# A change to a kernel

A Trainium2 kernel in raw Bass. Each change is traced through the code before it is run; then its result is given, and at the end why.

## The inputs

From the reference program:

~~~python
D_MODEL = 1024
BATCH = 1
SEQ = 256
DEPTH = 2
N_MIXERS = 4
EPS = 1e-6
Q_BLOCK = 128
CHUNK = 128
MLA_HEADS = 8
MLA_NOPE = 128
MLA_ROPE = 64
MLA_V = 128
MLA_Q_LORA = 384
MLA_KV_LORA = 256
ROPE_THETA = 10000.0
DIFF_HEADS = 8
DIFF_HD = D_MODEL // (2 * DIFF_HEADS)
MLSTM_HEADS = 8
MLSTM_QK = D_MODEL // 2 // MLSTM_HEADS
MLSTM_V = D_MODEL // MLSTM_HEADS
RET_HEADS = D_MODEL // 256
RET_QK = 256
RET_V = 2 * D_MODEL // RET_HEADS
FFN_HIDDEN = 2816
CONV_W = 3
DEPTH_2 = 1
HEAD_DIM = 64
MOBA_HEADS = 8
MOBA_BLOCK = 256
MOBA_TOPK = 3
DSA_HEADS = 8
DSA_MAX_TOPK = 256
IDX_HEADS = 8
IDX_DIM = 64
N_GROUPS = 4
EXPERTS_PER_GROUP = 8
N_EXPERTS = N_GROUPS * EXPERTS_PER_GROUP
EXPERT_TOPK = 2
EXPERT_FF = 512
DISPATCH_BLOCK = 256
Q_CHUNK = 128
RMS_EPS = 1e-6
NEG = -1e30
MOBA_WIDTH = MOBA_HEADS * HEAD_DIM
DSA_WIDTH = DSA_HEADS * HEAD_DIM
IDX_SCALE = (IDX_HEADS * IDX_DIM) ** -0.5
IN_COLS = sum(IN_SIZES)
SPLIT_POINTS = tuple(int(v) for v in np.cumsum(IN_SIZES)[:-1])
def setup_inputs(seed=0):
    out = dict(first_inputs(seed))
    for name, value in second_inputs(seed + 1).items():
        if name != "x":
            out[name + "_2"] = value
    return out
def setup_inputs(seed=0):
    import zlib
    import numpy as np
    out = dict(_drawn_inputs(seed))
    spreads = {}
    factors = {'ffn_conv_b': 3.262,
     'diff_subln_g': 3.859,
     'g_mix_2': 4.96,
     'g_ffn_2': 4.033,
     'b_group_2': 8.0,
     'b_expert_2': 8.0,
     'g_final_2': 2.836}
    for name, (base, spread) in spreads.items():
        noise = np.random.default_rng([zlib.crc32(name.encode()), seed]).standard_normal(out[name].shape)
        drawn = base * np.exp(spread * noise) if base else spread * noise
        out[name] = __import__('jax').numpy.asarray(drawn.astype(out[name].dtype))
    for name, factor in factors.items():
        out[name] = (out[name] * factor).astype(out[name].dtype)
    return out
~~~

## The kernel

This version passes the check below. Parts that the changes do not touch are left out, as marked.

~~~python
from contextlib import ExitStack
import numpy as np
import concourse.bass as bass
from concourse import mybir
F32 = mybir.dt.float32
F32R = mybir.dt.float32r
I32 = mybir.dt.int32
ALU = mybir.AluOpType
ACT = mybir.ActivationFunctionType
AX = mybir.AxisListType.X
P = 128
S = 256
NT = S // P
D = 1024
KT = D // P
EPS = 1e-6
# ... lines 17 to 20 left out
DH = 8
HD = 64
HD_SCALE = float(HD) ** -0.5
F = 2816
FT = F // P
FM = FT // 2
# ... lines 27 to 34 left out
PIECE = 2048
# ... lines 36 to 39 left out
C_ID, C_TRI, C_ONE, C_ZERO, C_IOTA = 0, 128, 256, 384, 512
# ... lines 41 to 44 left out
C_END = C_SIN + NT * HD
# ... lines 46 to 78 left out
    G, g = {}, 0
# ... lines 80 to 92 left out
        G[name] = g
        g += n
    W, w = {}, 0
# ... lines 96 to 101 left out
        W[name] = w
        w += n
    return G, W
def build(nc, A, cst, out):
    G, W = plan()
    ctx = ExitStack()
    with ctx:
        def sb(name, shape, dt=F32):
            return ctx.enter_context(nc.sbuf_tensor(name, shape, dt))
        def sem(name):
            return ctx.enter_context(nc.semaphore(name))
        bank = [ctx.enter_context(nc.psum_tensor(f"bank{b}", [P, 512], F32)) for b in range(8)]
# ... lines 114 to 118 left out
        cs = sb("cs", [P, C_END])
# ... lines 120 to 122 left out
        gpre, gpost = sb("gpre", [P, D]), sb("gpost", [P, D])
# ... lines 124 to 127 left out
        xn = sb("xn", [P, NT, D])
        xh, xl = sb("xh", [P, KT, S], F32R), sb("xl", [P, KT, S], F32R)
        hh, hl = sb("hh", [P, 4, S], F32R), sb("hl", [P, 4, S], F32R)
        st = sb("st", [P, 64])
        att = sb("att", [P, 4, 2, 2, 2])
        room = sb("room", [P, 11648])
        def view(at, n):
            return room[:, at:at + n]
        def r3(ap, **k):
            return ap.rearrange("p (a b) -> p a b", **k)
        qT, kT = r3(view(0, 2048), b=S), r3(view(2048, 2048), b=S)
        vtok = r3(view(4096, 2048), b=D)
        otok = r3(view(6144, 2048), b=D)
# ... lines 141 to 148 left out
        def prob(hd, j, maps, t, k0=0, n=S):
# ... lines 150 to 176 left out
        xT = r3(view(8192, 2048), b=S)
        flag = sb("flag", [P, 1], I32)
        wi, top8 = sb("wi", [P, NT, 8]), sb("top8", [P, NT, 8])
        ss_o, rs_o = sb("ss_o", [P, 16]), sb("rs_o", [P, 16])
# ... lines 181 to 187 left out
        bank_full = [sem(f"bank_full{b}") for b in range(8)]
        bank_moved = [sem(f"bank_moved{b}") for b in range(8)]
        arrived = [sem(f"arrived{b}") for b in range(RING)]
        chunks_used = sem("chunks_used")
        piece_here = [sem(f"piece_here{b}") for b in range(RING)]
# ... lines 193 to 200 stand in the diff
        down_squares, down_ready = sem("down_squares"), sem("down_ready")
        roped = sem("roped")
        post_squares = sem("post_squares")
        neg_max, exped, probs = sem("neg_max"), sem("exped"), sem("probs")
        o_ready, scored, mixed_ready = sem("o_ready"), sem("scored"), sem("mixed_ready")
        lam_dots, lam_exps = sem("lam_dots"), sem("lam_exps")
        up_full, centre, conv_done = sem("up_full"), sem("centre"), sem("conv_done")
        conv_step, g_squared, g_inner, tanhed, g_half, hid_high, hid_ready = (
            sem(n) for n in ("conv_step", "g_squared", "g_inner", "tanhed", "g_half", "hid_high", "hid_ready"))
        params_set, ffn_full = sem("params_set"), sem("ffn_full")
        logits_max, logits_exp, mask_ready, flag_ready = (
            sem(n) for n in ("logits_max", "logits_exp", "mask_ready", "flag_ready"))
        sel_ready, selg_ready, xg_full, xg_ready, h1_full, h3_full, silu_ready, hidden_ready = (
            sem(n) for n in ("sel_ready", "selg_ready", "xg_full", "xg_ready", "h1_full", "h3_full",
                             "silu_ready", "hidden_ready"))
        hidT_full, hidT_ready, sgT_full, sgT_ready, y_full, y_ready, pos_step, moe_full = (
            sem(n) for n in ("hidT_full", "hidT_ready", "sgT_full", "sgT_ready", "y_full", "y_ready",
                             "pos_step", "moe_full"))
        out_ready, stored = sem("out_ready"), sem("stored")
        def full(eng, g):
            eng.wait_ge(bank_full[g % 8], g // 8 + 1)
        def moved(eng, g):
            eng.wait_ge(bank_moved[g % 8], g // 8 + 1)
# ... lines 224 to 227 left out
        def have(eng, c, turn):
            eng.wait_ge(arrived[c], 32 * turn + 32)
# ... lines 230 to 232 left out
        cos = r3(cs[:, C_COS:C_COS + NT * HD], b=HD)
        sin = r3(cs[:, C_SIN:C_SIN + NT * HD], b=HD)
        WIDTH = [PIECE] * W["end"]
# ... lines 236 to 241 stand in the diff
            def load(p, moves, turn=0):
                if p >= RING:
                    sp.wait_ge(low_ready, p - RING + 1 + RING * turn)
                for dst, src in moves:
                    sp.dma_start(dst, src).then_inc(piece_here[p % RING], 16)
# ... lines 247 to 253 left out
                    p += 1
            def rows_on(dst, src):
# ... lines 256 to 272 stand in the diff
            for l in range(2):
                for w in range(2):
                    rows_on(prow[44 * w:44 * w + 44, 2 * l, :], A["ffn_conv_w"][l, w])
# ... lines 276 to 281 left out
            sp.dma_start(lamp[:, :, :].rearrange("p a b -> p (a b)"),
                         A["diff_lambda"][0].rearrange("a b -> (a b)").partition_broadcast(P)).then_inc(s_gains, 16)
            sp.dma_start(br[:, 0:NG], A["b_group_2"][0].partition_broadcast(P)).then_inc(s_gains, 16)
            sp.dma_start(br[:, NG:], A["b_expert_2"][0].partition_broadcast(P)).then_inc(s_gains, 16)
            sp.dma_start(wr[:, :, 0:NG], A["w_group_2"][0].rearrange("(k p) n -> p k n", p=P)).then_inc(s_gains, 16)
            sp.dma_start(wr[:, :, NG:], A["w_expert_2"][0].rearrange("(k p) n -> p k n", p=P)).then_inc(s_gains, 16)
# ... lines 288 to 342 left out
            def pair(i, turn, first=False):
                for x, (name, k, n) in enumerate([("w1_2", KT, EF), ("w3_2", KT, EF), ("w2_2", 4, D)]):
                    for e in range(2):
# ... lines 346 to 348 left out
                        if not first:
                            sp.wait_ge(chunks_used, c + 1 + (turn - 1) * SLOTS)
                        elif c == 0:
                            sp.wait_ge(low_ready, W["end"])
                        elif c == 3:
                            sp.wait_ge(pieces_used, W["end"])
# ... lines 355 to 361 left out
            sp.wait_ge(flag_ready, 1)
# ... lines 363 to 367 left out
            sp.wait_ge(out_ready, NT)
            sp.dma_start(out[0].rearrange("(t p) d -> p t d", p=P), xn[:, :, :]).then_inc(stored, 16)
            sp.wait_ge(stored, 16)
        @block.gpsimd
        def _(pool):
            def lows(p, n=PIECE, turn=0):
                pool.wait_ge(high_ready, p + 1 + RING * turn)
# ... lines 375 to 389 left out
        def _(pe):
# ... lines 391 to 401 left out
            def product(out_, a, b, start, stop):
                first = pe.matmul(out_, a[0], b[0], start=start, stop=False)
                pe.matmul(out_, a[0], b[1], start=False, stop=False)
                return first, pe.matmul(out_, a[1], b[0], start=False, stop=stop)
            def transposes(g, blocks):
                b = begin(g)
                at = 0
                for n, src in enumerate(blocks):
                    rows, cols = src.shape[0], src.shape[1]
                    ins = pe.transpose(b[0:cols, at:at + rows], src, ident[0:rows, 0:rows])
                    if n == 0 and len(blocks) > 1:
                        behind(ins)
# ... lines 414 to 425 stand in the diff
                for ct in sorted(cols, key=lambda ct: group[ct]):
                    begin(group[ct])
                k0 = 0
                for n, ks in enumerate(k_counts):
                    p = p0 + n
                    pe.wait_ge(low_ready, p + 1)
                    w = parts(p, ks, sum(widths))
                    for ct in sorted(cols, key=lambda ct: group[ct]):
# ... lines 434 to 439 stand in the diff
                                                 k0 + k == 0, n == len(k_counts) - 1 and k == ks - 1)
                            behind(first)
# ... lines 442 to 444 left out
                    k0 += ks
            def by_feature(g, ws, x, kt):
# ... lines 447 to 452 stand in the diff
                end(ins, g)
            def square_out(name, p0, x):
                by_token(G[name], p0, x, [2] * (x[0].shape[1] // 2), [512, 512], order=lambda c, t: 2 * t + c)
            def attention(base, heads, maps, q_of, k_of, values, by_tokens, ready):
                sc, tr, ou, _ = attention_groups(base, heads, maps)
                for g in ready:
                    moved(pe, g)
                for s in range(heads + 3):
                    if s < heads:
                        for j in range(maps):
                            b = begin(sc[s, j])
                            for t in range(NT):
                                qs, ks = q_of(s, j), k_of(s, j)
                                for n in range(len(qs)):
                                    ins = pe.matmul(b[:, t * S:t * S + S], qs[n][:, t * P:t * P + P], ks[n],
                                                    start=n == 0, stop=n == len(qs) - 1)
                                    if t == 0:
                                        behind(ins)
                            end(ins, sc[s, j])
                    if 2 <= s < heads + 2:
                        hd = s - 2
                        pe.wait_ge(probs, att_done[0] + hd + 1)
                        b = begin(tr[hd])
                        for k in range(NT):
                            for t in range(NT):
                                ins = pe.transpose(b[:, k * S + t * P:k * S + t * P + P],
                                                   prob(hd, 0, maps, t, k * P, P), ident)
                        end(ins, tr[hd])
                    if s >= 3:
                        hd = s - 3
                        moved(pe, tr[hd])
                        b = begin(ou[hd])
                        if by_tokens:
                            for t in range(NT):
                                for k in range(NT):
                                    ins = pe.matmul(b[:, t * P:t * P + P], pT[:, hd % 2, k, t * P:t * P + P],
                                                    values(hd, k), start=k == 0, stop=k == NT - 1)
                        else:
                            v = [values(hd, k) for k in range(NT)]
                            m = v[0].shape[1]
                            at = 64 * (hd % 2) if m == 64 else 0
                            for k in range(NT):
                                ins = pe.matmul(b[at:at + m, 0:S], v[k], pT[:, hd % 2, k, :],
                                                start=k == 0, stop=k == NT - 1)
                        end(ins, ou[hd])
                att_done[0] += heads
# ... lines 499 to 502 left out
            X = (xh, xl)
            pe.wait_ge(s_const, 16)
# ... lines 505 to 554 left out
            pe.wait_ge(s_rows, 9 * 16)
# ... lines 556 to 560 left out
            def ffn(l):
                b = W[f"ffn{l}"]
                n0 = l * FT
                def up(p, j, turn=0):
                    pe.wait_ge(low_ready, p + 1 + RING * turn)
# ... lines 566 to 571 stand in the diff
                    ins.then_inc(up_full, 1)
                    owed[0] += 1
                def down(p, j, n, turn=0, start=False, stop=False):
                    pe.wait_ge(low_ready, p + 1 + RING * turn)
                    w = parts(p, 2, D)
                    for x in range(2):
                        pe.wait_ge(hid_ready, n + (n0 + 1 + x))
                        for t in range(NT):
                            for hf in range(2):
                                first, ins = product(bank[4 + 2 * t + hf][:, :],
                                                     [y[:, (j + x) % 4, t * P:t * P + P] for y in (hh, hl)],
# ... lines 583 to 590 stand in the diff
                for m in range(1, 3):
                    up(b + 3 * m - 1, 2 * m)
# ... lines 593 to 603 left out
            for n in range(8):
                pe.wait_ge(low_ready, W["qk"] + n + 1)
# ... lines 606 to 656 left out
            def halves(ap):
# ... lines 658 to 667 left out
            for t in range(NT):
                pe.wait_ge(mixed_ready, t + 1)
                for q in range(2):
                    transposes(G["mix_t"] + 2 * t + q, [siga[:, t, P * k:P * k + P] for k in range(4 * q, 4 * q + 4)])
            for g in range(4):
                moved(pe, G["mix_t"] + g)
# ... lines 674 to 682 stand in the diff
            b = begin(G["pos"])
            tri, one, zero = (cs[:, c:c + P] for c in (C_TRI, C_ONE, C_ZERO))
# ... lines 685 to 776 left out
        def _(act):
            ready = [0]
            def high_of(p, n=PIECE, turn=0):
                act.wait_ge(piece_here[p % RING], 32 * (p // RING + 1) + 32 * turn)
                if p >= PARTS:
                    act.wait_ge(pieces_used, p - PARTS + 1 + RING * turn)
                act.activation(high[:, p % PARTS, 0:n], raw[:, p % RING, 0:n], ACT.Copy).then_inc(high_ready, 1)
            def split(last):
                while ready[0] <= min(last, W["end"] - 1):
                    high_of(ready[0], WIDTH[ready[0]])
                    ready[0] += 1
            def squares(dst, src, junk, done):
                act.activation(junk, src, ACT.Square, accum_out=dst).then_inc(done, 1)
# ... lines 790 to 796 stand in the diff
            def copy(g, dst, src, func=ACT.Copy):
                full(act, g)
                act.activation(dst, src, func).then_inc(bank_moved[g % 8], 1)
# ... lines 800 to 822 stand in the diff
                for s in range(heads + 3):
                    c = s % 2
                    if s < heads:
                        act.wait_ge(neg_max, heads_done[0] + s + 1)
                        if maps == 2 and s >= 2:
                            full(act, tr[s - 2])
                        for j in range(maps):
                            for t in range(NT):
                                src = sc_sb[:, c, j, t, :] if biased else bank[sc[s, 0] % 8][:, t * S:t * S + S]
                                ins = act.activation(prob(s, j, maps, t), src, ACT.Exp,
                                                     bias=att[:, 1, c, j, t:t + 1], scale=scale,
                                                     accum_out=att[:, 2, c, j, t:t + 1])
                                if biased:
                                    ins.then_inc(exped, 1)
                                elif t == NT - 1:
                                    ins.then_inc(bank_moved[sc[s, 0] % 8], 1)
                    if 2 <= s < heads + 2:
                        g = tr[s - 2]
                        copy(g, pT[:, s % 2].rearrange("p k q -> p (k q)"), bank[g % 8][:, :])
# ... lines 842 to 850 stand in the diff
                squares(st[:, 6 + t:7 + t], bank[(G["mla_down"] + t) % 8][:, 0:QL], view(6144 + QL * t, QL), down_squares)
            split(W["uq"] + 1)
            for t in range(NT):
# ... lines 854 to 861 stand in the diff
                copy(g, view(512 * x, 512), bank[g % 8][:, :])
            for n in range(2):
                split(W["ukv"] + n + 2)
# ... lines 865 to 876 left out
            def tile(n, b, par):
                act.wait_ge(up_full, 1 + n)
                for a in range(2):
                    act.activation(fbuf[b][a], bank[b][:, a * S:a * S + S], ACT.Identity,
                                   bias=par(3, a), scale=par(1, a)).then_inc(centre, 1)
                act.wait_ge(conv_done, 1 + n)
                act.activation(fbuf[b][2], fbuf[b][0], ACT.Square, scale=0.044715 ** 0.5).then_inc(g_squared, 1)
                act.wait_ge(g_inner, 1 + n)
                act.activation(fbuf[b][5], fbuf[b][3], ACT.Tanh, scale=(2 / np.pi) ** 0.5).then_inc(tanhed, 1)
            def ffn(l):
                b = W[f"ffn{l}"]
                n0 = l * FT
# ... lines 889 to 918 stand in the diff
                split(W["v"] + 2 * hf + 3)
                for t in range(NT):
# ... lines 921 to 939 stand in the diff
            split(W["qa"] + 3)
            for t in range(NT):
# ... lines 942 to 959 left out
            for a, name, sig in [("a", "moba_att", siga), ("b", "dsa_att", sigb)]:
# ... lines 961 to 965 left out
                split(W["g" + a] + 6)
                def output(g, hd, b):
                    at = 64 * (hd % 2)
# ... lines 969 to 979 stand in the diff
            def pair(n):
                act.wait_ge(h1_full, 1 + n)
# ... lines 982 to 984 left out
                for hf in range(2):
                    act.wait_ge(y_full, 2 * n + (1 + hf))
                    act.activation(ysb[:, 512 * hf:512 * hf + 512], bank[1 + hf][:, :], ACT.Copy).then_inc(y_ready, 1)
# ... lines 988 to 996 left out
        def _(dve):
            steps = [0]
            def link(ins):
                steps[0] += 1
                ins.then_inc(vec, 1)
# ... lines 1002 to 1013 stand in the diff
            def blocks(ap, n):
                return ap[:, 0:n * P].rearrange("p (a b) -> p a b", b=P)
            x_parts = [0]
            def low_part(g, low_, high_, src, scale=None):
                x_parts[0] += 1
                dve.wait_ge(x_high, x_parts[0])
                if scale is None:
                    ins = dve.tensor_tensor(low_, src, high_, ALU.subtract)
# ... lines 1022 to 1062 stand in the diff
                    last = rotations["last"]
                    dve.wait_ge(last, rotations[last.name])
                rotations[done.name] = rotations.get(done.name, 0) + 1
                rotations["last"] = done
                src = bank[g % 8][:, off:off + nh * HD].rearrange("p (h two d) -> p h two d", two=2, d=32)
# ... lines 1068 to 1076 left out
                if dst is None:
                    dve.tensor_tensor(rr[:, t, 0:nh * HD], rt[:, 0, 0:nh * HD], rt[:, 1, 0:nh * HD],
                                      ALU.add).then_inc(roped, 1)
                else:
                    a, b = (rt[:, y, 0:HD].unsqueeze(1).to_broadcast([P, 2, HD]) for y in range(2))
                    dve.tensor_tensor(dst, a, b, ALU.add).then_inc(done, 1)
            exps_done = [0]
            def attention(base, heads, maps, scale, bias=None, output=None):
                sc, tr, ou, _ = attention_groups(base, heads, maps)
                for s in range(heads + 3):
                    if s < heads:
                        c = s % 2
                        for j in range(maps):
                            g = sc[s, j]
                            full(dve, g)
                            src = bank[g % 8][:, :].rearrange("p (t k) -> p t k", t=NT)
                            if bias:
                                ap, factor = bias(s)
                                dve.scalar_tensor_tensor(sc_sb[:, c, j], ap, factor, src, ALU.mult,
                                                         ALU.add).then_inc(bank_moved[g % 8], 1)
                                moved(dve, g)
                                src = sc_sb[:, c, j]
                            link(dve.tensor_reduce(att[:, 0, c, j, :], src, AX, ALU.max))
                        dve.tensor_scalar(att[:, 1, c, 0:maps, :], att[:, 0, c, 0:maps, :], -scale, None,
                                          ALU.mult).then_inc(neg_max, 1)
                    if 1 <= s <= heads:
                        hd, c = s - 1, (s - 1) % 2
                        if bias:
                            exps_done[0] += NT * maps
                            dve.wait_ge(exped, exps_done[0])
                        else:
                            moved(dve, sc[hd, 0])
                        link(dve.reciprocal(att[:, 3, c, 0:maps, :], att[:, 2, c, 0:maps, :]))
                        if maps == 2:
                            link(dve.tensor_scalar(att[:, 3, c, 1, :], att[:, 3, c, 1, :], st[:, 14:15], None, ALU.mult))
                            for t in range(NT):
                                p1 = prob(hd, 1, maps, t)
                                ins = dve.tensor_scalar(p1, p1, att[:, 3, c, 1, t:t + 1], None, ALU.mult)
                            link(ins)
                        for t in range(NT):
                            p0, r0 = prob(hd, 0, maps, t), att[:, 3, c, 0, t:t + 1]
                            if maps == 2:
                                ins = dve.scalar_tensor_tensor(p0, p0, r0, prob(hd, 1, maps, t), ALU.mult, ALU.add)
                            else:
                                ins = dve.tensor_scalar(p0, p0, r0, None, ALU.mult)
# ... lines 1122 to 1129 stand in the diff
            dve.wait_ge(s_mla, 32)
            for t in range(NT):
                dve.scalar_tensor_tensor(cqn[:, t, :], bank[(g + t) % 8][:, 0:QL], st[:, 20 + t:21 + t],
                                         gpost[:, 0:QL], ALU.mult, ALU.mult).then_inc(bank_moved[(g + t) % 8], 1)
            dve.wait_ge(down_squares, 4)
            rsqrt(st[:, 22:24], st[:, 8:10], 2, 1.0 / KVL)
            for t in range(NT):
# ... lines 1137 to 1143 stand in the diff
                dve.tensor_copy(krT[:, t * P:t * P + P], bank[g % 8][:, 2 * P:3 * P])
                x = [y[:, 3:5, t * P:t * P + P] for y in (xl, xh)]
                low_part(g, x[0], x[1], blocks(bank[g % 8], 2))
# ... lines 1147 to 1163 left out
            def tile(n, b, par):
# ... lines 1165 to 1176 left out
                dve.scalar_tensor_tensor(fbuf[b][3], fbuf[b][2], 1.0, x[0], ALU.add, ALU.mult).then_inc(g_inner, 1)
                dve.wait_ge(tanhed, n + 1)
                dve.scalar_tensor_tensor(fbuf[b][2], fbuf[b][5], 1.0, x[0], ALU.add, ALU.mult).then_inc(g_half, 1)
# ... lines 1180 to 1196 left out
            dve.wait_ge(s_gains, 5 * 16)
# ... lines 1198 to 1200 left out
            dve.tensor_reduce(st[:, 10:12], lp, AX, ALU.add).then_inc(lam_dots, 1)
            dve.wait_ge(lam_exps, 1)
            link(dve.tensor_tensor(st[:, 14:15], st[:, 12:13], st[:, 13:14], ALU.subtract))
            link(dve.tensor_scalar(st[:, 14:15], st[:, 14:15], LAM_INIT, -1.0, ALU.add, ALU.mult))
            link(dve.tensor_scalar(st[:, 15:16], subT[:, :], 1.0 - LAM_INIT, None, ALU.mult))
# ... lines 1206 to 1223 stand in the diff
            ffn(1)
            post(3, range(4, 8), None)
            x_transposed("x4", 4)
# ... lines 1227 to 1285 left out
            for g in [*range(G["pa"], G["pa"] + 4), *range(G["pb"], G["pb"] + 4)]:
                moved(dve, g)
# ... lines 1288 to 1294 stand in the diff
                    full(dve, g)
                    x = h[:, t, 512 * hf:512 * hf + 512]
                    dve.tensor_tensor(x, x, bank[g % 8][:, :], ALU.add).then_inc(bank_moved[g % 8], 1)
                moved(dve, G["hyb_o"] + 2 * t + 1)
# ... lines 1299 to 1305 stand in the diff
                g = G["router"] + t
                full(dve, g)
                dve.tensor_tensor(lg[:, t, :], bank[g % 8][:, 0:NG + NE], br[:, :], ALU.add).then_inc(bank_moved[g % 8], 1)
# ... lines 1309 to 1356 left out
            dve.tensor_reduce(st[:, 25:26], bank[g % 8][:, 2 * NE:3 * NE], AX, ALU.max).then_inc(bank_moved[g % 8], 1)
            moved(dve, g)
            dve.tensor_scalar(flag[:, :], st[:, 25:26], CAP + 0.5, None, ALU.is_gt).then_inc(flag_ready, 1)
# ... lines 1360 to 1366 left out
            def take(n):
                dve.wait_ge(xg_full, 1 + n)
                for q in range(2):
                    dve.tensor_copy(XgT[:, 4 * q:4 * q + 4, :], blocks(bank[2 + q], 4)).then_inc(xg_ready, 1)
# ... lines 1371 to 1414 left out
def kernel(**inputs):
# ... lines 1416 to 1424 left out
    cst = nc.dram_tensor("constants", (P, C_END), F32, kind="ExternalInput").ap()
# ... lines 1426 to 1429 left out
~~~

## The check

Each version is built for the chip and then run in the instruction-level simulator with its race detector on. The run must end, and the outputs must be finite and agree with the reference within bounds. A version can fail by a data race, a semaphore race, a deadlock, NaN or inf, wrong values, a read of memory that it has not written, or a refusal by the build. The simulator fills memory that was never written with NaN and refuses most reads of bytes that still belong to an earlier tile.

## Change 1, to the kernel above

~~~diff
--- before.py
+++ after.py
@@ -193,8 +193,8 @@
         high_ready, low_ready, pieces_used = sem("high_ready"), sem("low_ready"), sem("pieces_used")
         x_high = sem("x_high")
         gpre_here, gpost_here = sem("gpre_here"), sem("gpost_here")
-        s_const, s_rows, s_x, s_gains, s_mla = (
-            sem(n) for n in ("s_const", "s_rows", "s_x", "s_gains", "s_mla"))
+        s_const, s_tables, s_rows, s_x, s_gains, s_mla = (
+            sem(n) for n in ("s_const", "s_tables", "s_rows", "s_x", "s_gains", "s_mla"))
         vec = sem("vec")
         h_ready, h_squares = sem("h_ready"), sem("h_squares")
         xn_ready = sem("xn_ready")
@@ -236,6 +236,9 @@
         for name, widths in [("dq", [5 * QL, 3 * QL]), ("dkv", [6 * (KVL + MR), 2 * (KVL + MR)]),
                              ("uq", [3 * 384] * 4), ("ki", [8 * 72])]:
             WIDTH[W[name]:W[name] + len(widths)] = widths
+        TILES = [(t, 0) for t in range(NT)]
+        TILE_HALVES = [(t, q) for t in range(NT) for q in range(2)]
+        HALVES = [(t, q) for q in range(2) for t in range(NT)]
         block = ctx.enter_context(nc.Block())
         @block.sync
         def _(sp):
@@ -256,17 +259,19 @@
                 sp.dma_start(dst, src.rearrange("(r m) -> r m", m=P)).then_inc(s_rows, 16)
             def pre_gains(n, src):
                 if n:
-                    sp.wait_ge(xn_ready, 2 * n)
+                    sp.wait_ge(xn_ready, 4 * n)
                 sp.dma_start(gpre[:, :], src.partition_broadcast(P)).then_inc(gpre_here, 16)
             def post_gains(n, src):
                 sp.wait_ge(*((h_ready, 2 * n) if n else (down_ready, 2)))
                 sp.dma_start(gpost[:, :], src.partition_broadcast(P)).then_inc(gpost_here, 16)
-            sp.dma_start(h[:, :, :], A["x"][0].rearrange("(t p) d -> p t d", p=P)).then_inc(s_x, 16)
-            sp.dma_start(cs[:, :], cst).then_inc(s_const, 16)
+            for t in range(NT):
+                sp.dma_start(h[:, t, :], A["x"][0, t * P:t * P + P, :]).then_inc(s_x, 16)
             pre_gains(0, A["norm_g"][0, 0])
+            sp.dma_start(cs[:, C_ID:C_ID + P], cst[:, C_ID:C_ID + P]).then_inc(s_const, 16)
             two = [(0, 4, 0, 512), (4, 4, 0, 512)]
             weights(W["dq"], A["mla_w_dq"][0], [(0, 5, 0, QL), (5, 3, 0, QL)])
             weights(W["dkv"], A["mla_w_dkv"][0], [(0, 6, 0, KVL + MR), (6, 2, 0, KVL + MR)])
+            sp.dma_start(cs[:, P:], cst[:, P:]).then_inc(s_tables, 16)
             sp.dma_start(gpost[:, 0:QL], A["mla_q_norm_g"][0].partition_broadcast(P)).then_inc(s_mla, 16)
             sp.dma_start(gpost[:, QL:QL + KVL], A["mla_kv_norm_g"][0].partition_broadcast(P)).then_inc(s_mla, 16)
             weights(W["uq"], A["mla_w_uq"][0], [(0, 3, 384 * n, 384) for n in range(4)])
@@ -414,12 +419,18 @@
                     at += rows
                 end(ins, g)
             def x_transposed(name, site):
-                for t in range(NT):
-                    pe.wait_ge(xn_ready, 2 * site + t + 1)
-                    for q in range(2):
-                        transposes(G[name] + 2 * t + q, [xn[:, t, P * k:P * k + P] for k in range(4 * q, 4 * q + 4)])
-                for g in range(4):
-                    moved(pe, G[name] + g)
+                for q in range(2):
+                    for t in range(NT):
+                        pe.wait_ge(xn_ready, 4 * site + 2 * q + t + 1)
+                        transposes(G[name] + 2 * q + t, [xn[:, t, P * k:P * k + P] for k in range(4 * q, 4 * q + 4)])
+                for t in range(NT):
+                    moved(pe, G[name] + t)
+                late.extend([G[name] + 2, G[name] + 3])
+            late = []
+            def k_tile(k):
+                if k == 4:
+                    while late:
+                        moved(pe, late.pop(0))
             def by_token(g0, p0, x, k_counts, widths, order=None):
                 cols = [(c, t) for c in range(len(widths)) for t in range(NT)]
                 group = {ct: g0 + (order(*ct) if order else n) for n, ct in enumerate(cols)}
@@ -434,6 +445,7 @@
                         c, t = ct
                         at = sum(widths[:c])
                         for k in range(ks):
+                            k_tile(k0 + k)
                             first, ins = product(bank[group[ct] % 8][:, 0:widths[c]],
                                                  [y[:, k0 + k, t * P:t * P + P] for y in x],
                                                  [y[:, k, at:at + widths[c]] for y in w],
@@ -447,6 +459,7 @@
                 b = begin(g)
                 for n, w in enumerate(ws):
                     for k in range(kt):
+                        k_tile(k)
                         first, ins = product(b[:, n * S:n * S + S], [y[:, k] for y in w], [y[:, k, :] for y in x],
                                              k == 0, k == kt - 1)
                         behind(first)
@@ -566,6 +579,7 @@
                     w = [y[:, p % PARTS, :].rearrange("p (k a n) -> p k a n", a=2, n=P) for y in (high, low)]
                     for a in range(2):
                         for k in range(KT):
+                            k_tile(k)
                             first, ins = product(bank[j % 4][:, a * S:a * S + S], [y[:, k, a, :] for y in w],
                                                  [y[:, k, :] for y in X], k == 0, k == KT - 1)
                             behind(first)
@@ -583,8 +597,8 @@
                                                      [y[:, x, 512 * hf:512 * hf + 512] for y in w],
                                                      start and x == 0, stop and x == 1)
                                 behind(first)
-                    if stop:
-                        ins.then_inc(ffn_full, 1)
+                                if stop and x == 1:
+                                    ins.then_inc(ffn_full, 1)
                     owed[0] += 1
                 up(b, 0)
                 up(b + 1, 1)
@@ -674,9 +688,11 @@
             square_out("hyb_o", W["wout"], X)
             x_transposed("x5", 5)
             pe.wait_ge(s_gains, 16 * 5)
+            pe.wait_ge(s_tables, 16)
             for t in range(NT):
                 b = begin(G["router"] + t)
                 for k in range(KT):
+                    k_tile(k)
                     ins = pe.matmul(b[:, 0:NG + NE], xT[:, k, t * P:t * P + P], wr[:, k, :], start=k == 0, stop=k == KT - 1)
                 end(ins, G["router"] + t)
             pe.wait_ge(mask_ready, 1)
@@ -790,7 +806,7 @@
             def h_sums(site):
                 for t in range(NT):
                     if site == 0:
-                        act.wait_ge(s_x, 16)
+                        act.wait_ge(s_x, 32)
                     else:
                         act.wait_ge(h_ready, 2 * (site - 1) + t + 1)
                     squares(st[:, t:t + 1], h[:, t, :], xn[:, t, :], h_squares)
@@ -800,23 +816,21 @@
             def high_part(g, dst, src, scale=1.0):
                 full(act, g)
                 act.activation(dst, src, ACT.Copy, scale=scale).then_inc(x_high, 1)
-            def high_tiles(name, first, n, halves=2, scale=1.0):
-                for t in range(NT):
-                    for q in range(halves):
-                        g = G[name] + halves * t + q
-                        high_part(g, xh[:, first + n * q:first + n * q + n, t * P:t * P + P],
-                                  bank[g % 8][:, 0:n * P].rearrange("p (a b) -> p a b", b=P), scale)
+            def high_tiles(name, order, n, first=0, scale=1.0):
+                for x, (t, q) in enumerate(order):
+                    g = G[name] + x
+                    high_part(g, xh[:, first + n * q:first + n * q + n, t * P:t * P + P],
+                              bank[g % 8][:, 0:n * P].rearrange("p (a b) -> p a b", b=P), scale)
             def tiles(g, dst, t, n):
                 copy(g, dst[:, 0:n, t * P:t * P + P], bank[g % 8][:, 0:n * P].rearrange("p (a b) -> p a b", b=P))
             def out_sums(banks):
                 for n, (b, wait) in enumerate(banks):
                     wait(act)
-                    squares(st[:, 2 + n:3 + n], bank[b][:, :], xn[:, n // 2, 512 * (n % 2):512 * (n % 2) + 512],
-                            post_squares)
+                    squares(st[:, 2 + n:3 + n], bank[b][:, :], view(6400 + 512 * n, 512), post_squares)
             def group_banks(g0):
                 return [((g0 + n) % 8, lambda e, g=g0 + n: full(e, g)) for n in range(4)]
             def ffn_banks(l):
-                return [(4 + n, lambda e: e.wait_ge(ffn_full, l + 1)) for n in range(4)]
+                return [(4 + n, lambda e, n=n: e.wait_ge(ffn_full, 4 * l + n + 1)) for n in range(4)]
             heads_done = [0]
             def attention(base, heads, maps, scale, biased, output):
                 sc, tr, ou, _ = attention_groups(base, heads, maps)
@@ -842,9 +856,9 @@
                     if s >= 3:
                         output(ou[s - 3], s - 3, bank[ou[s - 3] % 8])
                 heads_done[0] += heads
+            h_sums(0)
             split(1)
-            h_sums(0)
-            high_tiles("x0", 0, 4)
+            high_tiles("x0", HALVES, 4)
             split(W["dkv"] + 1)
             for t in range(NT):
                 full(act, G["mla_down"] + t)
@@ -854,8 +868,8 @@
                 full(act, G["mla_down"] + 2 + t)
                 squares(st[:, 8 + t:9 + t], bank[(G["mla_down"] + 2 + t) % 8][:, 0:KVL],
                         view(6144 + 2 * QL + KVL * t, KVL), down_squares)
-            high_tiles("mla_t", 0, 3, 1)
-            high_tiles("mla_t2", 3, 2, 1)
+            high_tiles("mla_t", TILES, 3)
+            high_tiles("mla_t2", TILES, 2, first=3)
             for x in range(4):
                 split(W["uq"] + x + 2)
                 g = G["mla_qn"] + x
@@ -889,30 +903,29 @@
                 for m in range(3):
                     for x in range(2):
                         j = 2 * m + x
-                        split(b + 3 * m + 1 + x)
+                        split(b + 3 * m + 2 + x)
                         tile(n0 + j, j % 4, lambda w, a: convT[:, l, w, a, j:j + 1])
-                    split(b + 3 * m + 3)
+                    split(b + 3 * m + 4)
                 with act.Fori(0, 4) as i:
                     for s in range(2):
                         for x in range(2):
-                            high_of(b + 10 + 3 * s + x, turn=i)
+                            high_of(b + 11 + 3 * s + x, turn=i)
                             if s == 0 and x == 0:
                                 act.wait_ge(params_set, i + (4 * l + 1))
                             j = 2 * s + x
                             tile(4 * i + (n0 + 6 + j), (6 + j) % 4, lambda w, a: cpar[:, w, a, j:j + 1])
-                        high_of(b + 12 + 3 * s, turn=i)
-                ready[0] = b + 3 * FM + 1
-                split(b + 3 * FM + 1)
+                        high_of(b + 13 + 3 * s, turn=i)
+                ready[0] = b + 3 * FM + 2
             h_sums(1)
-            high_tiles("x1", 0, 4)
+            high_tiles("x1", HALVES, 4)
             ffn(0)
             out_sums(ffn_banks(0))
             h_sums(2)
-            high_tiles("x2", 0, 4)
+            high_tiles("x2", HALVES, 4)
             act.wait_ge(lam_dots, 1)
             act.activation(st[:, 12:14], st[:, 10:12], ACT.Exp).then_inc(lam_exps, 1)
             for x in range(8):
-                split(W["qk"] + x + 2)
+                split(W["qk"] + x + 3)
                 g = G["diff_q"] + x
                 copy(g, view(512 * x, 512), bank[g % 8][:, :])
             for hf in range(2):
@@ -921,19 +934,23 @@
                     g = G["diff_v"] + 2 * hf + t
                     copy(g, vtok[:, t, 512 * hf:512 * hf + 512], bank[g % 8][:, :])
             split(W["v"] + 6)
-            attention(G["diff_att"], DH, 2, HD_SCALE, True,
-                      lambda g, hd, b: copy(g, otok[:, :, P * hd:P * hd + P],
-                                            b[:, 0:S].rearrange("p (t d) -> p t d", t=NT)))
+            def head_out(g, hd, b):
+                full(act, g)
+                for t in range(NT):
+                    act.activation(xl[:, hd, t * P:t * P + P], b[:, t * P:t * P + P], ACT.Square,
+                                   accum_out=ss_o[:, 8 * t + hd:8 * t + hd + 1])
+                copy(g, otok[:, :, P * hd:P * hd + P], b[:, 0:S].rearrange("p (t d) -> p t d", t=NT))
+            attention(G["diff_att"], DH, 2, HD_SCALE, True, head_out)
             act.wait_ge(o_ready, 1)
-            high_tiles("diff_t", 0, 4, scale=st[:, 15:16])
+            high_tiles("diff_t", TILE_HALVES, 4, scale=st[:, 15:16])
             split(W["diff_wo"] + 5)
             out_sums(group_banks(G["diff_o"]))
             h_sums(3)
-            high_tiles("x3", 0, 4)
+            high_tiles("x3", HALVES, 4)
             ffn(1)
             out_sums(ffn_banks(1))
             h_sums(4)
-            high_tiles("x4", 0, 4)
+            high_tiles("x4", HALVES, 4)
             split(W["ki"] + 2)
             for t in range(NT):
                 tiles(G["qi_t"] + t, qiT, t, 4)
@@ -969,11 +986,11 @@
                     high_part(g, hh[at:at + 64, hd // 2, :], b[at:at + 64, 0:S])
                 attention(G[name], 8, 1, HD_SCALE, True, output)
                 split(W["p" + a] + 3)
-            high_tiles("mix_t", 0, 4)
+            high_tiles("mix_t", TILE_HALVES, 4)
             split(W["end"])
             h_sums(5)
             for t in range(NT):
-                tiles(G["x5"] + 2 * t, xT, t, 4)
+                tiles(G["x5"] + t, xT, t, 4)
             for n in range(2):
                 act.wait_ge(logits_max, n + 1)
                 act.activation(r_exp[n], r_dif[n], ACT.Exp).then_inc(logits_exp, 1)
@@ -1002,12 +1019,21 @@
                 dve.wait_ge(vec, steps[0])
             def rsqrt(dst, src, n, scale):
                 v, a = st[:, 32:32 + n], st[:, 48:48 + n]
+                if n == 2:
+                    v2 = st[:, 34:36]
+                    dve.tensor_scalar(v2, src, -0.5 * scale, -0.5 * EPS, ALU.mult, ALU.add)
                 link(dve.tensor_scalar(v, src, scale, EPS, ALU.mult, ALU.add))
                 link(dve.tensor_scalar(a.bitcast(I32), v.bitcast(I32), 1, None, ALU.arith_shift_right))
                 link(dve.tensor_scalar(dst.bitcast(I32), a.bitcast(I32), -1, 0x5f3759df, ALU.mult, ALU.add))
                 for _ in range(3):
-                    link(dve.tensor_tensor(a, dst, dst, ALU.mult))
-                    link(dve.scalar_tensor_tensor(a, a, -0.5, v, ALU.mult, ALU.mult))
+                    if n == 2:
+                        for c in range(2):
+                            y = dst[:, c:c + 1]
+                            ins = dve.tensor_scalar(a[:, c:c + 1], y, y, v2[:, c:c + 1], ALU.mult, ALU.mult)
+                        link(ins)
+                    else:
+                        link(dve.tensor_tensor(a, dst, dst, ALU.mult))
+                        link(dve.scalar_tensor_tensor(a, a, -0.5, v, ALU.mult, ALU.mult))
                     link(dve.scalar_tensor_tensor(dst, a, 1.5, dst, ALU.add, ALU.mult))
             def spread(ap, *shape):
                 return ap.unsqueeze(len(ap.shape)).to_broadcast([P, *shape])
@@ -1022,41 +1048,40 @@
                 else:
                     ins = dve.scalar_tensor_tensor(low_, src, scale, high_, ALU.mult, ALU.subtract)
                 ins.then_inc(bank_moved[g % 8], 1)
-            def low_tiles(name, first, n, halves=2, scale=None):
-                for t in range(NT):
-                    for q in range(halves):
-                        g = G[name] + halves * t + q
-                        x = [y[:, first + n * q:first + n * q + n, t * P:t * P + P] for y in (xl, xh)]
-                        low_part(g, x[0], x[1], blocks(bank[g % 8], n), scale)
+            def low_tiles(name, order, n, first=0, scale=None):
+                for i, (t, q) in enumerate(order):
+                    g = G[name] + i
+                    x = [y[:, first + n * q:first + n * q + n, t * P:t * P + P] for y in (xl, xh)]
+                    low_part(g, x[0], x[1], blocks(bank[g % 8], n), scale)
             def normed(site):
                 dve.wait_ge(h_squares, 2 * site + 2)
                 rsqrt(st[:, 16:18], st[:, 0:2], 2, 1.0 / D)
                 dve.wait_ge(gpre_here, 16 * (site + 1))
-                for t in range(NT):
-                    dve.scalar_tensor_tensor(xn[:, t, :], h[:, t, :], st[:, 16 + t:17 + t], gpre[:, :],
+                for t, q in HALVES:
+                    x = slice(512 * q, 512 * q + 512)
+                    dve.scalar_tensor_tensor(xn[:, t, x], h[:, t, x], st[:, 16 + t:17 + t], gpre[:, x],
                                              ALU.mult, ALU.mult).then_inc(xn_ready, 1)
             def x_transposed(name, site):
                 normed(site)
-                low_tiles(name, 0, 4)
+                low_tiles(name, HALVES, 4)
             def post(site, banks, ring_groups):
-                dve.wait_ge(post_squares, 4 * site + 4)
-                link(dve.tensor_tensor(st[:, 18:20], st[:, 2:6].rearrange("p (t h) -> p t h", h=2)[:, :, 0],
-                                       st[:, 2:6].rearrange("p (t h) -> p t h", h=2)[:, :, 1], ALU.add))
-                rsqrt(st[:, 16:18], st[:, 18:20], 2, 1.0 / D)
                 dve.wait_ge(gpost_here, 16 * (site + 1))
                 for n, b in enumerate(banks):
                     t, hf = divmod(n, 2)
-                    ins = dve.scalar_tensor_tensor(xn[:, t, 512 * hf:512 * hf + 512], bank[b][:, :], st[:, 16 + t:17 + t],
-                                                   gpost[:, 512 * hf:512 * hf + 512], ALU.mult, ALU.mult)
+                    dve.wait_ge(post_squares, 4 * site + n + 1)
+                    ins = dve.tensor_tensor(xn[:, t, 512 * hf:512 * hf + 512], bank[b][:, :],
+                                            gpost[:, 512 * hf:512 * hf + 512], ALU.mult)
                     ins.then_inc(bank_moved[b] if ring_groups else vec, 1)
-                if ring_groups:
-                    for g in ring_groups:
-                        moved(dve, g)
-                else:
+                if not ring_groups:
                     steps[0] += 4
-                    dve.wait_ge(vec, steps[0])
-                for t in range(NT):
-                    dve.tensor_tensor(h[:, t, :], h[:, t, :], xn[:, t, :], ALU.add).then_inc(h_ready, 1)
+                sums = st[:, 2:6].rearrange("p (t h) -> p t h", h=2)
+                link(dve.tensor_tensor(st[:, 18:20], sums[:, :, 0], sums[:, :, 1], ALU.add))
+                rsqrt(st[:, 16:18], st[:, 18:20], 2, 1.0 / D)
+                for g in ring_groups or []:
+                    moved(dve, g)
+                for t in range(NT):
+                    dve.scalar_tensor_tensor(h[:, t, :], xn[:, t, :], st[:, 16 + t:17 + t], h[:, t, :],
+                                             ALU.mult, ALU.add).then_inc(h_ready, 1)
             rotations = {}
             def rope(g, t, nh, dst=None, done=roped, off=0):
                 if rotations:
@@ -1122,8 +1147,8 @@
                         ins.then_inc(probs, 1)
                     if s >= 3 and output:
                         output(ou[s - 3], s - 3, bank[ou[s - 3] % 8])
-            dve.wait_ge(s_const, 16)
             x_transposed("x0", 0)
+            dve.wait_ge(s_tables, 16)
             g = G["mla_down"]
             dve.wait_ge(down_squares, 2)
             rsqrt(st[:, 20:22], st[:, 6:8], 2, 1.0 / QL)
@@ -1137,7 +1162,7 @@
                 dve.scalar_tensor_tensor(ckvn[:, t, :], bank[(g + 2 + t) % 8][:, 0:KVL], st[:, 22 + t:23 + t],
                                          gpost[:, QL:QL + KVL], ALU.mult, ALU.mult)
                 rope(g + 2 + t, t, 1, krr[:, t, :].rearrange("p (a b) -> p a b", a=2), down_ready, off=KVL)
-            low_tiles("mla_t", 0, 3, 1)
+            low_tiles("mla_t", TILES, 3)
             for t in range(NT):
                 g = G["mla_t2"] + t
                 dve.wait_ge(x_high, x_parts[0] + 1)
@@ -1206,18 +1231,11 @@
             attention(G["diff_att"], DH, 2, HD_SCALE, lambda s: (dist, -(2.0 ** -(s + 1.0)) / HD_SCALE))
             for hd in range(DH):
                 moved(dve, attention_groups(G["diff_att"], DH, 2)[2][hd])
-            sq = r3(view(0, NT * D), b=D)
-            for t in range(NT):
-                ins = dve.tensor_tensor(sq[:, t], otok[:, t], otok[:, t], ALU.mult)
-            link(ins)
-            for t in range(NT):
-                ins = dve.tensor_reduce(ss_o[:, 8 * t:8 * t + 8], sq[:, t].rearrange("p (h d) -> p h d", d=P), AX, ALU.add)
-            link(ins)
             rsqrt(rs_o[:, 0:16], ss_o[:, 0:16], 16, 1.0 / P)
             for t in range(NT):
                 o3 = otok[:, t].rearrange("p (h d) -> p h d", d=P)
                 dve.tensor_tensor(o3, o3, spread(rs_o[:, 8 * t:8 * t + 8], 8, P), ALU.mult).then_inc(o_ready, 1)
-            low_tiles("diff_t", 0, 4, scale=st[:, 15:16])
+            low_tiles("diff_t", TILE_HALVES, 4, scale=st[:, 15:16])
             full(dve, G["diff_o"] + 3)
             post(2, [(G["diff_o"] + n) % 8 for n in range(4)], range(G["diff_o"], G["diff_o"] + 4))
             x_transposed("x3", 3)
@@ -1288,7 +1306,7 @@
             for t in range(NT):
                 dve.tensor_tensor(siga[:, t, :], siga[:, t, :],
                                   mtmp[:, 2 * t:2 * t + 2, :].rearrange("p a b -> p (a b)"), ALU.add).then_inc(mixed_ready, 1)
-            low_tiles("mix_t", 0, 4)
+            low_tiles("mix_t", TILE_HALVES, 4)
             for t in range(NT):
                 for hf in range(2):
                     g = G["hyb_o"] + 2 * t + hf
@@ -1299,7 +1317,7 @@
                 dve.tensor_copy(st[:, 24:25], h[:, t, 0:1]).then_inc(h_ready, 1)
             normed(5)
             for t in range(NT):
-                g = G["x5"] + 2 * t + 1
+                g = G["x5"] + NT + t
                 full(dve, g)
                 dve.tensor_copy(xT[:, 4:8, t * P:t * P + P], blocks(bank[g % 8], 4)).then_inc(bank_moved[g % 8], 1)
             for t in range(NT):
~~~

### Trace

1. The hunks in order:
- Semaphores: adds `s_tables`.
- Order lists: `TILES`, `TILE_HALVES`, `HALVES`.
- SP: `xn_ready` target becomes `4 * n`; `h` is loaded by two DMAs; `cs` is split into identity (`s_const`) and the rest (`s_tables`).
- PE: `x_transposed` goes q-major and leaves two groups in `late`; `k_tile` in `by_token`, `by_feature`, `up` and the router; `ffn_full` counts per bank; `s_tables` wait.
- ACT: `s_x` 32; `high_tiles` takes an order; `out_sums` junk moves from `xn` to `view(6400 + 512 * n, 512)`; `h_sums(0)` goes first; ffn and qk splits run one piece earlier; `head_out` takes squares into `xl` and `ss_o`; x5 groups renumbered.
- DVE: `rsqrt` for n == 2, `low_tiles`, `normed` by halves, `post` reordered, constants wait moved, diff squares removed, x5 groups renumbered.

2. Loads. Both `h` DMAs add 16 to `s_x`, and ACT waits 32, the full sum, so neither partial count can pass. DVE reads `h` only after `h_squares`. `cs[:, P:]` covers every table after C_ID = 0..127. PE waits `s_const` for `ident`; the printed tri/one/zero use comes after `pe.wait_ge(s_tables, 16)`. DVE drops its `s_const` wait, but x0 reads only `h`, `st`, `gpre` and banks; the `cos`/`sin` reads in `rope` follow `dve.wait_ge(s_tables, 16)`. Closed for printed readers.

3. `xn_ready`. `normed` makes 4 increments per site in the order (t0,q0), (t1,q0), (t0,q1), (t1,q1). PE waits `4 * site + 2 * q + t + 1`: at site 0 these are 1, 2, 3, 4; at site 5 they are 21 to 24. Each matches its half. `pre_gains(n)` waits 4n, so all four reads of `gpre` have finished before it is reloaded.

4. Group order. PE writes half q, tile t into `G[name] + 2 * q + t`; `HALVES` enumerates the same. `diff_t` and `mix_t` use `TILE_HALVES`; the printed mix loop uses `2 * t + q`, which agrees. `TILES` gives q = 0 and group t, so `first=3` selects rows 3:5 for `mla_t2`. At x5, ACT takes groups 0 and 1 into `xT[:, 0:4]`; DVE takes `NT + t` into `xT[:, 4:8]`. Closed.

5. Can a product read k tiles 4..7 before they are moved? Groups 2 and 3 hold k = 4..7. For x0, `dq` has k counts 5 and 3; the first column reaches k0 + k = 4 and drains `late` before that matmul. For x1 and x3, `up(b, 0)` drains it with a = 0, ahead of the Fori. The router calls it for x5. For a `by_feature` call with 8 tiles it fires at k = 4. Some consumers of x2 and x4 stand in omitted lines; the printed helpers cover them if used.
   Does the late wait deadlock? Groups 2 and 3 are moved by DVE after ACT's `x_high`, neither of which needs the later product.

6. `ffn_full`. With x == 1 and stop, the increments come for t, hf = 00, 01, 10, 11, which is bank 4 + n. ACT waits `4 * l + n + 1`: 1..4, then 5..8. The Trainium skill (TensorE) says MATMULs complete in program order, so bank 4 is finished while PE writes bank 5. Two engines then touch different banks, which the PSUM page allows.

7. `post`. DVE waits `post_squares >= 4 * site + n + 1` before reading bank n, so ACT's read of that bank has ended. Without ring groups, four `vec` increments raise `steps` by 4 and the next `link` waits on the total, covering all four `xn` writes. With ring groups, `moved` is waited before `h`. The result is h + (bank·gain)·rs, the same product regrouped. ACT's next junk write to `xn[:, t]` waits the matching `h_ready`. Moving the `gpost_here` wait earlier holds up no other engine: DVE formerly performed only statistics there.

8. Does the new junk range overwrite live data? It spans room columns 6400..8448. At site 2 this covers `otok` (6144..8192), whose transposes precede `diff_o` full. At sites 1 and 3 the ffn buffers' placement is in omitted lines. Later DVE use of the range is ordered by `post_squares`. The 256 columns past 8192 start `xT`, used only after x5. Whatever else is mapped there is not visible, so this remains a small open risk.

9. `rsqrt`, n == 2. `v2 = st[:, 34:36]`, `v` is 32:34, `a` is 48:50: disjoint. v2 = -0.5·(scale·src + EPS). Is unlinked v2 visible? The following `link` waits on v, a later instruction on the same engine. The VectorE page warns of stale same-engine reads without a semaphore or an intervening op; here there are both, and three linked ops separate v2 from its first use. `tensor_scalar(a, y, y, v2)` gives y·y·v2, with two fp32 [P,1] scalars of one dtype, all on one start partition. The second column's instruction carries the link. `dst` then becomes (a + 1.5)·dst, unchanged. The n = 16 form uses 32:48 at other times.

10. Splitting ahead: does ACT wait for a piece that PE cannot release? The printed indices give the order up0, up1, up2, up3, down01 (piece 4), up4, up5, down23 (7). The old code already made piece b+34 before `out_sums`: its loop ended at b + 33 and then ran `split(b+34)`. The new loop ends at b + 13 + 3 + 18 = b+34 and sets `ready` to b+35: the same set, without a gap or repeat. PARTS is not printed. A value of 2 would have made old `split(b+34)` need down20-21 released by a transpose that itself depends on `out_sums`, so PARTS is at least 3.
    With 3: before tile 0, piece b+2 needs b-1, released at up0. Before tile 6, b+11 needs up6 (piece 8), released at up7. Before tile 7, b+12 needs up7, released by down45's first matmul, which needs tile 4, already done. Before tile 9, b+15 needs up9, released at down67 after tile 6. In the last trip b+33 before tile 21 needs up21 (piece 30), released at down18-19, whose tile 18 is done; b+34 needs piece 31, released at down20-21 after tile 20. No cycle.
    `high_of` reads the full PIECE for b+34; shorter pieces would bring older finite columns that products do not address.

11. qk: `split(W["qk"] + x + 3)` needs piece qk + x, released by group x + 1. At x = 7 the releaser is a v product whose bank was held by an earlier diff group (0..3), already copied. Its own piece qk+8 was split at x = 5. Closed.

12. `head_out`. `full(act, g)` precedes two Squares that write `xl[:, hd, ...]` and `ss_o[:, 8 * t + hd]`, then a copy whose `bank_moved` releases DVE. The ScalarE queue is strict FIFO by the Trainium skill (PSUM), and DVE's `moved` over all 8 heads precedes `rsqrt(rs_o...)`. hd is 0..7 within KT = 8. x2's low parts in `xl` were last read by the v products, complete before attention. DVE refills `xl` only after ACT's later `x_high`. The sums equal the removed block's, since `otok` is a copy of the same bank. The removed links fenced the removed scratch and the removed block's own writes of `ss_o`.

13. No fault was found. The riskiest accesses are ACT's junk at 6400..8448 and the late waits. The first is closed for printed users by `full`/`ffn_full` before and `post_squares` after, the second by `k_tile` at k = 4. Unprinted room views and x4 consumers leave some doubt. The forecast is a pass.

Verdict before the run: it passes the check (chance of passing: 77 in 100).

### Result

The version passed the check.

## Why change 1 passed

A near version failed with a semaphore race:

~~~text
SemaphoreRace: PE (I-955) waits for semaphore $135 s_const >= 16, which can be met by SP (I-55) (incremented it to 16) and also by SP (I-64) (incremented it to 32): on hardware the wait may pass after either.
~~~

From that version to this one:

~~~diff
--- before.py
+++ after.py
@@ -194,6 +194,6 @@
         x_high = sem("x_high")
         gpre_here, gpost_here = sem("gpre_here"), sem("gpost_here")
-        s_const, s_rows, s_x, s_gains, s_mla = (
-            sem(n) for n in ("s_const", "s_rows", "s_x", "s_gains", "s_mla"))
+        s_const, s_tables, s_rows, s_x, s_gains, s_mla = (
+            sem(n) for n in ("s_const", "s_tables", "s_rows", "s_x", "s_gains", "s_mla"))
         vec = sem("vec")
         h_ready, h_squares = sem("h_ready"), sem("h_squares")
@@ -272,5 +272,5 @@
             weights(W["dq"], A["mla_w_dq"][0], [(0, 5, 0, QL), (5, 3, 0, QL)])
             weights(W["dkv"], A["mla_w_dkv"][0], [(0, 6, 0, KVL + MR), (6, 2, 0, KVL + MR)])
-            sp.dma_start(cs[:, P:], cst[:, P:]).then_inc(s_const, 16)
+            sp.dma_start(cs[:, P:], cst[:, P:]).then_inc(s_tables, 16)
             sp.dma_start(gpost[:, 0:QL], A["mla_q_norm_g"][0].partition_broadcast(P)).then_inc(s_mla, 16)
             sp.dma_start(gpost[:, QL:QL + KVL], A["mla_kv_norm_g"][0].partition_broadcast(P)).then_inc(s_mla, 16)
@@ -689,5 +689,5 @@
             x_transposed("x5", 5)
             pe.wait_ge(s_gains, 16 * 5)
-            pe.wait_ge(s_const, 32)
+            pe.wait_ge(s_tables, 16)
             for t in range(NT):
                 b = begin(G["router"] + t)
@@ -1149,5 +1149,5 @@
                         output(ou[s - 3], s - 3, bank[ou[s - 3] % 8])
             x_transposed("x0", 0)
-            dve.wait_ge(s_const, 32)
+            dve.wait_ge(s_tables, 16)
             g = G["mla_down"]
             dve.wait_ge(down_squares, 2)
~~~

The constants load is split into two DMAs, and this is where the change could most easily have broken. `sp.dma_start(cs[:, C_ID:C_ID + P], cst[:, C_ID:C_ID + P]).then_inc(s_const, 16)` brings the identity, and `sp.dma_start(cs[:, P:], cst[:, P:]).then_inc(s_tables, 16)` brings the tables. Each semaphore receives one increment of 16, so each wait for 16 can be met by its own DMA alone. PE waits `pe.wait_ge(s_const, 16)` for `ident` and `pe.wait_ge(s_tables, 16)` before the printed use of `tri`, `one` and `zero`; DVE waits `s_tables` before `rope`.

In the near version the second DMA also incremented `s_const`. The message names PE's wait for 16, met by SP I-55 (to 16) and also by SP I-64 (to 32). Those are the identity and table loads, sharing one count with no order between them. The rule comes from the message. The DMA page gives the chip's reason: a DMA's count of 16 arrives as up to 16 separate engine completions, so two DMAs in flight on one semaphore can fill the count before the first has landed. `ident` could then be read partly unwritten. The five `s_tables` lines remove that.

The trace in hindsight. Step 2 decided it, though it tested only the coverage of `cs` and the place of the waits, and applied the partial-count argument to `s_x`, not to `s_const`. Step 13 ranked other accesses as riskiest.

Step 10's bound on PARTS agrees with the printed indices: with 2, piece b+34 waits for `pieces_used` b+33, so for piece b+32, which is down20-21 (up20 is b+29, down18-19 is b+31). Its walk still takes the value 3, and the release of a piece by the next piece's first matmul, from left-out lines.

Two side remarks are inexact, without effect on the verdict. In step 5, "moved by DVE after ACT's `x_high`" does not hold at x5, where DVE waits only `full` before its copy into `xT[:, 4:8]`. In step 2, the list of what DVE reads for x0 leaves out `xh`, which `low_part` subtracts.

Steps 5, 8 and 11 also rest partly on left-out lines. The pass settles the junk range and late waits for the simulator only.

To carry over. When one DMA is split into two that can be in flight together and a consumer waits for the first alone, check that each has its own semaphore; a shared one is safe only where the wait is for the full sum, or where the second DMA's increment is ordered after that wait or after the first DMA's increment.
